# A change to a kernel

A Trainium2 kernel in raw Bass for eight cores. Each change is traced through the code before it is run; then its result is given, and at the end why.

## The inputs

From the reference program:

~~~python
D_MODEL = 1024
BATCH = 2
SEQ = 8192
DEPTH = 2
N_META = 16
CONV_WIDTH = 3
N_HEADS = 16
HEAD_DIM = 64
N_KV_HEADS = 4
Q_PER_KV = N_HEADS // N_KV_HEADS
WINDOW = 128
BLOCK = 128
ROPE_THETA = 10000.0
N_GROUPS = 4
EXPERTS_PER_GROUP = 8
N_EXPERTS = N_GROUPS * EXPERTS_PER_GROUP
TOP_K = 2
D_EXPERT = 256
N_A_LAYERS = DEPTH // 2
N_B_LAYERS = DEPTH - N_A_LAYERS
NORM_EPS = 1e-5
NEG_INF = -1e30
kernel_name = "yoco_shortconv_swa_sink_hier_moe"
def setup_inputs(seed: int = 0) -> dict:
    key = jax.random.key(seed)
    ks = jax.random.split(key, 21)
    D, F, E, G = D_MODEL, D_EXPERT, N_EXPERTS, N_GROUPS
    nrm = lambda k, s, sc: jax.random.normal(k, s, jnp.float32) * sc
    gain = lambda k, s: 1.0 + 0.02 * jax.random.normal(k, s, jnp.float32)
    return {
        "x": nrm(ks[0], (BATCH, SEQ, D), 1.0),
        "meta_tokens": nrm(ks[1], (N_META, D), 1.0),
        "conv_norm_g": gain(ks[2], (N_A_LAYERS, D)),
        "conv_w_in": nrm(ks[3], (N_A_LAYERS, D, 3 * D), D ** -0.5),
        "conv_w": nrm(ks[4], (N_A_LAYERS, CONV_WIDTH, D), CONV_WIDTH ** -0.5),
        "conv_w_out": nrm(ks[5], (N_A_LAYERS, D, D), D ** -0.5),
        "kv_norm_g": gain(ks[6], (D,)),
        "w_kv": nrm(ks[7], (D, 2 * N_KV_HEADS * HEAD_DIM), D ** -0.5),
        "attn_norm_g": gain(ks[8], (N_B_LAYERS, D)),
        "w_q": nrm(ks[9], (N_B_LAYERS, D, N_HEADS * HEAD_DIM), D ** -0.5),
        "w_o": nrm(ks[10], (N_B_LAYERS, N_HEADS * HEAD_DIM, D), (N_HEADS * HEAD_DIM) ** -0.5),
        "sinks": nrm(ks[11], (N_B_LAYERS, N_HEADS), 0.5),
        "ffn_norm_g": gain(ks[12], (DEPTH, D)),
        "router_group_w": nrm(ks[13], (DEPTH, D, G), D ** -0.5),
        "router_group_b": nrm(ks[14], (DEPTH, G), 0.01),
        "router_expert_w": nrm(ks[15], (DEPTH, D, E), D ** -0.5),
        "router_expert_b": nrm(ks[16], (DEPTH, E), 0.01),
        "w_gate": nrm(ks[17], (DEPTH, E, D, F), D ** -0.5),
        "w_up": nrm(ks[18], (DEPTH, E, D, F), D ** -0.5),
        "w_down": nrm(ks[19], (DEPTH, E, F, D), F ** -0.5),
        "final_norm_g": gain(ks[20], (D,)),
    }
~~~

## The kernel

This version passes the check below. Parts that the changes do not touch are left out, as marked.

~~~python
import numpy as np
from contextlib import ExitStack
import concourse.bass as bass
import concourse.mybir as mybir
from concourse.bass_utils import run_bass_kernel_spmd
F32 = mybir.dt.float32
BF16 = mybir.dt.bfloat16
ALU = mybir.AluOpType
AF = mybir.ActivationFunctionType
AX = mybir.AxisListType
D = 1024
NCH = 8
# ... lines 13 to 15 left out
OWN = 2048
TT = HALO + OWN
NKV = TT - 2
NKB = NKV // 128
NE = 32
# ... lines 21 to 26 left out
I32 = mybir.dt.int32
U16 = mybir.dt.uint16
def n_overflow(T):
    top = -(-(T - CAP) // 128)
    best = 0
    for k in range(1, 33):
        if k * (CAP + 1) > 2 * T:
            break
        best = max(best, min(k + (2 * T - k * (CAP + 1)) // 128, k * top))
    return best
CST = {}
NCST = 0
for _k, _n in (("base", 32), ("rest", 32), ("delta", 32), ("turn", 32), ("w4", 4), ("w32", 32), ("thr", 16), ("j", 40), ("i32", 32), ("one32", 32),
               ("p", 1), ("triu", 128)):
    CST[_k] = (NCST, _n)
    NCST += _n
STAGED = [[e for e in range(32) if e % 2 == 0], [e for e in range(32) if e % 3 != 2]]
NOV = [n_overflow(TT - 2), n_overflow(OWN)]
L0_CONV_TILES = [(0, 130)] + [(HALO + TW * k, TW) for k in range(OWN // TW)]
L0_MOE_TILES = [(2, 128)] + [(HALO + TW * k, TW) for k in range(OWN // TW)]
L1_TILES = [(HALO + TW * k, TW) for k in range(OWN // TW)]
def tile_idx(t0):
    return 0 if t0 < HALO else 1 + (t0 - HALO) // TW
class Buf:
    __slots__ = ("name", "w", "r", "bank")
    def __init__(self, name, bank=False):
        self.name = name
        self.bank = bank
# ... lines 55 to 58 left out
class Tracker:
    def __init__(self, nc, es, same_engine_sync=True):
        self.nc = nc
        self.eng = {"pe": nc.tensor, "act": nc.scalar, "dve": nc.vector, "pool": nc.gpsimd, "sp": nc.sync}
        self.sem = {k: es.enter_context(nc.semaphore("s_" + k)) for k in ("pe", "act", "dve", "pool")}
        self.tick = {k: 0 for k in self.sem}
        self.waited = {}
        self.dsem = {}
        self.es = es
        self.same = same_engine_sync
# ... lines 69 to 82 left out
        self.waited[key] = tick
# ... lines 84 to 101 left out
    def op(self, eng, fn, reads=(), writes=(), sig=True):
        self.deps(eng, reads, writes)
        ins = fn(self.eng[eng])
        t = self.tick[eng] + 1
        if sig:
            self.tick[eng] = t
            ins.then_inc(self.sem[eng], 1)
        for b in reads:
            b.r[eng] = t
        for b in writes:
            b.w = (eng, t)
            b.r = {}
        return t
    def new_dsem(self, name):
        if name not in self.dsem:
            self.dsem[name] = [self.es.enter_context(self.nc.semaphore("d_" + name)), 0]
    def dma(self, queue, dsem, items):
        self.new_dsem(dsem)
        for (_, _, reads, writes) in items:
# ... lines 121 to 126 left out
        for (_, _, reads, writes) in items:
# ... lines 128 to 132 left out
    def idma(self, dsem, items):
        self.new_dsem(dsem)
        for (_, _, _, _, _, reads, writes) in items:
            self.deps("pool", reads, writes)
        sem = self.dsem[dsem][0]
        for (o, idx, i, scatter, bound, _, _) in items:
            off = bass.IndirectOffsetOnAxis(ap=idx, axis=0)
            ins = self.eng["pool"].indirect_dma_start(out=o, out_offset=off if scatter else None, in_=i,
                                                      in_offset=None if scatter else off, bounds_check=self.bound(bound), oob_is_err=False)
            ins.then_inc(sem, 16)
            self.dsem[dsem][1] += 16
        cnt = self.dsem[dsem][1]
        for (_, _, _, _, _, reads, writes) in items:
            for b in reads:
                b.r[dsem] = cnt
            for b in writes:
                b.w = (dsem, cnt)
                b.r = {}
# ... lines 151 to 162 left out
def build_program(debug=None):
    nc = bass.Bass("TRN2", target_bir_lowering=False)
    def din(name, shape, dt=F32):
        return nc.dram_tensor(name, list(shape), dt, kind="ExternalInput").ap()
    xT = din("xT", [D, TT])
    gains_d = din("gains", [128, 6, 8])
    ident_d = din("ident", [128, 128])
# ... lines 170 to 175 left out
    wo_d = din("wo", [128, 8192])
# ... lines 177 to 184 left out
    wcat_d = [din("wcat%d" % l, [NE * 128, 6144]) for l in range(2)]
# ... lines 186 to 188 left out
    ys = nc.dram_tensor("ys", [NSLOT, D], I32).ap()
    wst = nc.dram_tensor("wst", [max(len(x) for x in STAGED) * 128, 6144], BF16).ap()
    if debug:
        dbg_h = nc.dram_tensor("dbg_h", [D, TT], F32, kind="ExternalOutput").ap()
    with ExitStack() as es:
        tr = Tracker(nc, es, same_engine_sync=SAME_ENGINE_SYNC)
        _cnt = [0]
        def sb(stack, name, shape, dt):
            _cnt[0] += 1
            return stack.enter_context(nc.sbuf_tensor("sb%d_%s" % (_cnt[0], name), list(shape), dt))
        h = sb(es, "h", [128, NCH, TT], F32)
        hB = [parts("h%d" % i) for i in range(9)]
        gains = sb(es, "gains_sb", [128, 6, 8], F32)
        ident = sb(es, "ident_sb", [128, 128], F32)
        onesb = sb(es, "onesb", [128, 128], BF16)
        epsb = sb(es, "epsb", [128, 1], F32)
        cB = Buf("consts")
        ps = es.enter_context(nc.psum_tensor("psb", [128, 4096], F32))
        psum = [ps[:, 512 * i:512 * (i + 1)] for i in range(8)]
        PB = [Buf("ps%d" % i, bank=True) for i in range(8)]
        def ph(bank, half, n=256, parts=128):
            return psum[bank][0:parts, half * 256: half * 256 + n]
        xT3 = xT.rearrange("(c p) t -> p c t", p=128)
        tr.dma("pool", "xTa", [(h[:, :, 0:HALO], xT3[:, :, 0:HALO], (), hB[0])])
        tr.dma("sp", "init", [
            (gains[:], gains_d[:], (), [cB]),
            (ident[:], ident_d[:], (), [cB]),
        ])
        cst = sb(es, "cst_sb", [128, NCST], F32)
        identb = sb(es, "identb", [128, 128], BF16)
        triu = sb(es, "triu", [128, 128], BF16)
        ones1 = sb(es, "ones1", [128, 128], BF16)
        slot = [sb(es, "slot%d" % i, [128, NKB, 2], I32) for i in range(2)]
        slotw = [sb(es, "slotw%d" % i, [128, NKB, 2], F32) for i in range(2)]
        cnt = [sb(es, "cnt%d" % i, [128, 32], F32) for i in range(2)]
# ... lines 224 to 228 left out
        def ynew():
            ysB.append(Buf("ys%d" % len(ysB)))
            return ysB[-1]
        esrow = sb(es, "esrow", [128, 512], BF16)
        esB = Buf("esrow")
        arena = sb(es, "arena", [128, 4, 6144], BF16)
        arB = [Buf("arena%d" % i) for i in range(24)]
        def AR(a, b):
            return arB[a // 1024:-(-b // 1024)]
        def slotB(p):
            return AR(p * 6144, (p + 1) * 6144)
        flat = arena[:, :, :].rearrange("p a b -> p (a b)")
        o_rx = [sb(es, "o_rx%d" % i, [128, NOV[i]], I32) for i in range(2)]
        o_rw = [sb(es, "o_rw%d" % i, [128, NOV[i]], I32) for i in range(2)]
        ovB = [Buf("ovf%d" % i) for i in range(2)]
        tr.dma("sp", "init", [(cst[:], cst_d[:], (), [cB])])
        def cc(k):
            a, n = CST[k]
            return cst[:, a:a + n]
        c_base, c_rest, c_delta, c_turn, c_w4, c_w32, c_thr, c_j, c_i32, c_one32, c_p = [
            cc(k) for k in ("base", "rest", "delta", "turn", "w4", "w32", "thr", "j", "i32", "one32", "p")]
        tr.op("dve", lambda e: e.tensor_copy(out=identb[:], in_=ident[:]), reads=[cB], writes=[cB])
        tr.op("dve", lambda e: e.tensor_copy(out=triu[:], in_=cc("triu")), reads=[cB], writes=[cB])
        tr.op("dve", lambda e: e.memset(ones1[:], 1.0), writes=[cB])
        tr.op("dve", lambda e: e.memset(onesb[:], 1.0 / D), writes=[cB])
        tr.op("dve", lambda e: e.memset(epsb[:], EPS), writes=[cB])
        def rmsnorm_stages(st, t0, n, gi, out_fn, xnB, scratch):
# ... lines 256 to 263 left out
            def SS(lo_, hi_):
                for c in range(lo_, hi_):
                    k = c % len(sq)
                    tr.op("pe", lambda e: e.matmul(ph(bank, 0, n), lhsT=onesb[:], rhs=sq[k][:, :n],
                                                   start=(c == 0), stop=(c == NCH - 1)),
                          reads=[sqB[k], cB], writes=[PB[bank]], sig=(c % 4 == 3))
            def RS():
                tr.op("act", lambda e: e.activation(out=rstd[:, :n], in_=ph(bank, 0, n), func=AF.Ln,
                                                    bias=epsb[:, 0:1], scale=1.0),
                      reads=[cB, PB[bank]], writes=[tB])
                tr.op("act", lambda e: e.activation(out=rstd[:, :n], in_=rstd[:, :n], func=AF.Exp, scale=-0.5),
                      reads=[], writes=[tB])
            def XN():
                for c in range(NCH):
                    tr.op("dve", lambda e: e.scalar_tensor_tensor(out=out_fn(c), in0=h[:, c, t0:t0 + n],
                                                                  scalar=gains[:, gi, c:c + 1], in1=rstd[:, :n],
                                                                  op0=ALU.mult, op1=ALU.mult),
                          reads=[hb[c], tB, cB], writes=[xnB[c]])
# ... lines 282 to 296 left out
        wstB = [Buf("wst%d" % i) for i in range(2 * max(len(x) for x in STAGED))]
        stB = [Buf("stq%d" % i) for i in range(4)]
        def stage(l, i):
            k, hf = i // 2, i % 2
            e = STAGED[l][k]
            tr.dma("pool", "st%d" % (i % 4), [(wst[k * 128:(k + 1) * 128, hf * 3072:(hf + 1) * 3072],
                                               wcat_d[l][e * 128:(e + 1) * 128, hf * 3072:(hf + 1) * 3072], (), [wstB[i], stB[i % 4]])])
        def stage_upto(l, n):
            while staged[l] < min(n, 2 * len(STAGED[l])):
# ... lines 306 to 308 left out
        def load_w(l, e, more=()):
            p = e % 3
            more = list(more)
            if e in STAGED[l]:
                k = STAGED[l].index(e)
                tr.dma("sp", "wb%d" % p, [(arena[:, p, :], wst[k * 128:(k + 1) * 128, :], wstB[2 * k:2 * k + 2], slotB(p) + more)])
                return
            tr.dma("pool", "we%d" % p, [(arena[:, p, :], wcat_d[l][e * 128:(e + 1) * 128, :], (), slotB(p) + more)])
        WE = ("wb0", "wb1", "wb2", "we0", "we1", "we2")
        def phase_conv():
            with ExitStack() as st_:
# ... lines 320 to 343 left out
                def SINKS():
# ... lines 345 to 348 left out
                    tr.dma("pool", "zero", [(xs[0:32 * CAP, :].rearrange("(a p) d -> p a d", p=128),
                                           zrow[:].bitcast(U16).unsqueeze(1).to_broadcast([128, 32 * CAP // 128, D]), [zB], xsB)])
# ... lines 351 to 367 left out
                NT = len(tiles)
# ... lines 369 to 431 left out
                seq = [(ti, j) for ti in range(NT) for j in range(NCH)]
# ... lines 433 to 501 left out
        def dispatch(l, ti, S, b_ss, b_rt, apart=False):
# ... lines 503 to 510 left out
            def XN(lo_, hi_):
                for c in range(lo_, hi_):
                    tr.op("dve", lambda e: e.scalar_tensor_tensor(out=x32[:, c, :n], in0=h[:, c, t0:t0 + n],
                                                                  scalar=gains[:, gi, c:c + 1], in1=rstd[:, :n],
                                                                  op0=ALU.mult, op1=ALU.mult),
                          reads=[hb[c], tB, cB], writes=[x32B[c]])
# ... lines 517 to 521 left out
            def V(fn, r, w, more_r=(), more_w=()):
                tr.op("dve", fn, reads=[rB[k] for k in r.split()] + [cB] + list(more_r), writes=[rB[k] for k in w.split()] + list(more_w))
            A = lambda fn, r, w: tr.op("act", fn, reads=[rB[k] for k in r.split()], writes=[rB[k] for k in w.split()])
            T = lambda k: S[k][:, 0:nb, :]
            bc = lambda ap, w: ap.to_broadcast([128, nb, w])
            row = lambda ap, w: ap.unsqueeze(1).to_broadcast([128, nb, w])
            def ROUTE():
                for c in range(NCH):
                    tr.op("pe", lambda e: e.matmul(ps[0:36, b_rt * 512:b_rt * 512 + n], lhsT=S["wr"][:, c, :], rhs=x32[:, c, :n],
                                                   start=(c == 0), stop=(c == NCH - 1)),
                          reads=[x32B[c], S["rB"]], writes=[PB[b_rt]], sig=(c == NCH - 1))
# ... lines 533 to 535 left out
            def LOGITS():
                for b in range(nb):
                    tr.op("pe", lambda e: e.transpose(out=ps[:, b_rt * 512 + 64 * b:b_rt * 512 + 64 * b + 36],
                                                      in_=S["lgT"][:, 128 * b:128 * b + 128], identity=ident[0:36, 0:36]),
                          reads=[S["lgTB"], cB], writes=[PB[b_rt]], sig=(b == nb - 1))
                tr.op("dve", lambda e: e.tensor_tensor(
                    out=T("lg"), in0=ps[:, b_rt * 512:b_rt * 512 + 64 * nb].rearrange("p (b x) -> p b x", b=nb)[:, :, 0:36],
                    in1=row(S["rb"][:], 36), op=ALU.add),
# ... lines 544 to 558 left out
            def PICK_group(gl, el):
                V(lambda e: e.tensor_reduce(out=T("gmax"), in_=gl, axis=AX.X, op=ALU.max), "lg", "gmax")
                V(lambda e: e.tensor_tensor(out=T("gm"), in0=gl, in1=bc(T("gmax"), 4), op=ALU.is_ge), "lg gmax", "gm")
                V(lambda e: e.tensor_tensor(out=T("gsh"), in0=gl, in1=bc(T("gmax"), 4), op=ALU.subtract), "lg gmax", "gsh")
                V(lambda e: e.tensor_tensor(out=T("gm"), in0=T("gm"), in1=row(c_w4, 4), op=ALU.mult), "gm", "gm")
                V(lambda e: e.tensor_reduce(out=T("tm"), in_=T("gm"), axis=AX.X, op=ALU.max), "gm", "tm")
                V(lambda e: e.tensor_tensor(out=T("gm"), in0=T("gm"), in1=bc(T("tm"), 4), op=ALU.is_equal), "gm tm", "gm")
                V(lambda e: e.tensor_scalar(out=T("gm"), in0=T("gm"), scalar1=-1.0, scalar2=1e30,
                                            op0=ALU.add, op1=ALU.mult), "gm", "gm")
                V(lambda e: e.tensor_tensor(out=T("em").rearrange("p b (g x) -> p b g x", g=4),
                                            in0=el.rearrange("p b (g x) -> p b g x", g=4),
                                            in1=T("gm").unsqueeze(3).to_broadcast([128, nb, 4, 8]), op=ALU.add), "lg gm", "em")
            def PICK_top(s_, v_):
                V(lambda e: e.tensor_reduce(out=T(v_), in_=T("em"), axis=AX.X, op=ALU.max), "em", v_)
                V(lambda e: e.tensor_tensor(out=T(s_), in0=T("em"), in1=bc(T(v_), 32), op=ALU.is_ge), "em " + v_, s_)
                V(lambda e: e.tensor_tensor(out=T(s_), in0=T(s_), in1=row(c_w32, 32), op=ALU.mult), s_, s_)
                V(lambda e: e.tensor_reduce(out=T("tm"), in_=T(s_), axis=AX.X, op=ALU.max), s_, "tm")
                V(lambda e: e.tensor_tensor(out=T(s_), in0=T(s_), in1=bc(T("tm"), 32), op=ALU.is_equal), s_ + " tm", s_)
                if s_ == "sel1":
                    V(lambda e: e.scalar_tensor_tensor(out=T("em"), in0=T("sel1"), scalar=-1e30, in1=T("em"),
                                                       op0=ALU.mult, op1=ALU.add), "sel1 em", "em")
            def PICK_sum():
                V(lambda e: e.tensor_tensor(out=S["selb"][:, 0:nb, :], in0=T("sel1"), in1=T("sel2"), op=ALU.add), "sel1 sel2", "selb")
                V(lambda e: e.tensor_tensor(out=T("dv"), in0=T("v2"), in1=T("v1"), op=ALU.subtract), "v1 v2", "dv")
            def PICK_weights():
                V(lambda e: e.tensor_reduce(out=T("gsum"), in_=T("gsh"), axis=AX.X, op=ALU.add), "gsh", "gsum")
                V(lambda e: e.scalar_tensor_tensor(out=T("den"), in0=T("dv"), scalar=1.0, in1=T("gsum"),
                                                   op0=ALU.add, op1=ALU.mult), "dv gsum", "den")
                V(lambda e: e.reciprocal(out=slotw[l][:, blk0:blk0 + nb, 0:1], in_=T("den")), "den", "", (), [swB[l][ti]])
                V(lambda e: e.tensor_tensor(out=slotw[l][:, blk0:blk0 + nb, 1:2], in0=slotw[l][:, blk0:blk0 + nb, 0:1],
                                            in1=T("dv"), op=ALU.mult), "dv", "", [swB[l][ti]], [swB[l][ti]])
            def ROWS(b):
                def go():
                    q = (blk0 + b) % S["nxr"]
                    pv = ps[:, b_rt * 512:b_rt * 512 + 512].bitcast(BF16)
                    for c in range(NCH):
                        tr.op("pe", lambda e: e.transpose(out=pv[:, c * 128:(c + 1) * 128], in_=xnb[:, c, 128 * b:128 * b + 128],
                                                          identity=identb[:]),
                              reads=[xnbB[c // 4], cB], writes=[PB[b_rt]], sig=(c == NCH - 1))
# ... lines 598 to 600 left out
            def PLACE():
                base = b_rt * 512
                selb = S["selb"]
                for b in range(nb):
                    for b2 in range(b + 1):
                        tr.op("pe", lambda e: e.matmul(ps[:, base + 32 * b:base + 32 * b + 32],
                                                       lhsT=(triu if b2 == b else ones1)[:], rhs=selb[:, b2, :],
                                                       start=(b2 == 0), stop=(b2 == b)),
                              reads=[rB["selb"], cB], writes=[PB[b_rt]], sig=False)
                for b in range(nb):
                    tr.op("pe", lambda e: e.matmul(ps[:, base + 64:base + 96], lhsT=ones1[:], rhs=selb[:, b, :],
                                                   start=(b == 0), stop=(b == nb - 1)),
                          reads=[rB["selb"], cB], writes=[PB[b_rt]], sig=(b == nb - 1))
                V(lambda e: e.tensor_tensor(out=T("pos"), in0=ps[:, base:base + 32 * nb].rearrange("p (b x) -> p b x", b=nb),
                                            in1=row(cnt[l][:], 32), op=ALU.add), "", "pos", [cntB[l], PB[b_rt]])
                V(lambda e: e.tensor_tensor(out=cnt[l][:], in0=ps[:, base + 64:base + 96], in1=cnt[l][:], op=ALU.add),
                  "", "", [cntB[l], PB[b_rt]], [cntB[l]])
            def SLOTS():
                V(lambda e: e.tensor_tensor(out=T("tt"), in0=T("pos"), in1=row(c_turn, 32), op=ALU.mult), "pos", "tt")
                V(lambda e: e.tensor_tensor(out=T("tt"), in0=T("tt"), in1=row(c_delta, 32), op=ALU.add), "tt", "tt")
                V(lambda e: e.scalar_tensor_tensor(out=T("tt"), in0=T("pos"), scalar=float(CAP), in1=T("tt"),
                                                   op0=ALU.is_ge, op1=ALU.mult), "pos tt", "tt")
                V(lambda e: e.tensor_tensor(out=T("val"), in0=T("pos"), in1=row(c_base, 32), op=ALU.add), "pos", "val")
                V(lambda e: e.tensor_tensor(out=T("val"), in0=T("val"), in1=T("tt"), op=ALU.add), "val tt", "val")
                V(lambda e: e.scalar_tensor_tensor(out=T("tt"), in0=T("pos"), scalar=128.0, in1=row(c_rest, 32),
                                                   op0=ALU.is_ge, op1=ALU.mult), "pos", "tt")
                V(lambda e: e.tensor_tensor(out=T("val"), in0=T("val"), in1=T("tt"), op=ALU.add), "val tt", "val")
            def SEND():
                for k, s_ in enumerate(("sel1", "sel2")):
                    V(lambda e: e.tensor_tensor(out=T("tt"), in0=T("val"), in1=T(s_), op=ALU.mult), "val " + s_, "tt")
                    V(lambda e: e.tensor_reduce(out=S["sf"][:, 0:nb, k:k + 1], in_=T("tt"), axis=AX.X, op=ALU.add), "tt", "sf")
                V(lambda e: e.tensor_copy(out=slot[l][:, blk0:blk0 + nb, :], in_=S["sf"][:, 0:nb, :]), "sf", "", (), [slB[l][ti]])
                for b in range(nb):
                    q = (blk0 + b) % S["nxr"]
                    tr.idma("sc%d" % q, [(xs[:], slot[l][:, blk0 + b, k:k + 1], S["xr"][q][:].bitcast(U16), True, NSLOT - 1,
                                          [S["xrB"][q], slB[l][ti]], [xsB[q]]) for k in range(2)])
            nop = [lambda: None] if apart else []
            rows = [ROWS(b) for b in range(nb)]
            SQ0, SS0, SQ1, SS1, _ = nst
            if len(S["ns"][0]) == NCH:
                head = [lambda: (SQ0(), SQ1())] + nop + [lambda: (SS0(), SS1())]
            else:
                head = [SQ0, lambda: (SS0(), SQ1()), SS1]
            place = [lambda: PICK(3), PLACE] if apart else [lambda: (PICK(3), PLACE())]
            return (head + [lambda: XN(0, 4), lambda: (XN(4, 8), XNB())] + nop
                    + ([ROUTE, LGT] if apart else [lambda: (ROUTE(), LGT())]) + [lambda: (LOGITS(), PICK(0), rows[0]()), lambda: (PICK(1), [f_() for f_ in rows[1:]]), lambda: PICK(2)]
                    + place + [SLOTS, SEND])
        o_g = sb(es, "o_g", [128, 32, 16], F32)
        o_t = {k: sb(es, "o_" + k, [128, n], F32) for k, n in
               (("nov", 32), ("cum", 32), ("le", 32), ("lc", 32), ("ej", 1), ("cp", 1), ("bj", 1), ("cn", 1), ("up", 1), ("v", 4), ("t", NOV[0]))}
        def overflow_setup(l, bank):
            J = NOV[l]
            O, oB = o_t, ovB[l]
            V = lambda fn, more=(): tr.op("dve", fn, reads=[oB, cB, cntB[l]] + list(more), writes=[oB])
            a = lambda k: O[k][:]
            t = O["t"][:, 0:J]
            V(lambda e: e.tensor_tensor(out=o_g[:], in0=cnt[l][:].unsqueeze(2).to_broadcast([128, 32, 16]),
                                        in1=c_thr.unsqueeze(1).to_broadcast([128, 32, 16]), op=ALU.is_gt))
            V(lambda e: e.tensor_reduce(out=a("nov"), in_=o_g[:], axis=AX.X, op=ALU.add))
            V(lambda e: e.tensor_tensor_scan(out=a("cum"), data0=c_one32, data1=a("nov"), initial=0.0, op0=ALU.mult, op1=ALU.add))
            V(lambda e: e.tensor_tensor(out=a("le"), in0=a("cum"), in1=c_p.to_broadcast([128, 32]), op=ALU.is_le))
            V(lambda e: e.tensor_reduce(out=a("ej"), in_=a("le"), axis=AX.X, op=ALU.add))
            V(lambda e: e.tensor_tensor(out=a("lc"), in0=a("le"), in1=a("cum"), op=ALU.mult))
            V(lambda e: e.tensor_reduce(out=a("cp"), in_=a("lc"), axis=AX.X, op=ALU.max))
            V(lambda e: e.tensor_tensor(out=a("le"), in0=c_i32, in1=a("ej").to_broadcast([128, 32]), op=ALU.is_equal))
            V(lambda e: e.tensor_tensor(out=a("lc"), in0=a("le"), in1=cnt[l][:], op=ALU.mult))
            V(lambda e: e.tensor_reduce(out=a("cn"), in_=a("lc"), axis=AX.X, op=ALU.add))
            V(lambda e: e.tensor_tensor(out=a("bj"), in0=c_p, in1=a("cp"), op=ALU.subtract))
            V(lambda e: e.tensor_scalar(out=a("bj"), in0=a("bj"), scalar1=128.0, scalar2=0.0, op0=ALU.mult, op1=ALU.add))
            V(lambda e: e.tensor_scalar(out=a("up"), in0=a("ej"), scalar1=16.0, scalar2=-2.0, op0=ALU.is_ge, op1=ALU.mult))
            v = lambda k: O["v"][:, k:k + 1]
            V(lambda e: e.tensor_scalar(out=v(0), in0=a("up"), scalar1=1.0, scalar2=1.0, op0=ALU.mult, op1=ALU.add))
            V(lambda e: e.tensor_tensor(out=v(1), in0=a("bj"), in1=v(0), op=ALU.mult))
            V(lambda e: e.scalar_tensor_tensor(out=v(1), in0=a("ej"), scalar=float(OVROWS), in1=v(1), op0=ALU.mult, op1=ALU.add))
            V(lambda e: e.scalar_tensor_tensor(out=v(1), in0=a("up"), scalar=float(15 * OVROWS + 1) / 2, in1=v(1), op0=ALU.mult, op1=ALU.add))
            V(lambda e: e.tensor_tensor(out=v(2), in0=a("cn"), in1=a("bj"), op=ALU.subtract))
            V(lambda e: e.tensor_scalar(out=v(3), in0=a("ej"), scalar1=128.0, scalar2=0.0, op0=ALU.mult, op1=ALU.add))
            for k in range(4):
                tr.op("pe", lambda e: e.transpose(out=psum[bank][:, 128 * k:128 * k + 128], in_=v(k).to_broadcast([128, 128]), identity=ident[:]),
                      reads=[oB, cB], writes=[PB[bank]], sig=(k == 3))
            c = lambda k: psum[bank][:, 128 * k:128 * k + J]
            pb = [PB[bank]]
            V(lambda e: e.tensor_scalar(out=t, in0=c(2), scalar1=-float(CAP), scalar2=c_p, op0=ALU.add, op1=ALU.is_le), pb)
            V(lambda e: e.scalar_tensor_tensor(out=t, in0=t, scalar=float(1 << 20), in1=c(1), op0=ALU.mult, op1=ALU.add), pb)
            V(lambda e: e.tensor_scalar(out=t, in0=t, scalar1=float(32 * CAP), scalar2=0.0, op0=ALU.add, op1=ALU.add))
            V(lambda e: e.scalar_tensor_tensor(out=t, in0=c(0), scalar=c_p, in1=t, op0=ALU.mult, op1=ALU.add), pb)
            V(lambda e: e.tensor_copy(out=o_rx[l][:], in_=t))
            V(lambda e: e.tensor_scalar(out=t, in0=c(3), scalar1=c_p, scalar2=0.0, op0=ALU.add, op1=ALU.add), pb)
            V(lambda e: e.tensor_copy(out=o_rw[l][:], in_=t))
        def phase_moe(l, tiles, final_gi=None):
            with ExitStack() as st_:
                NB = sum(n // 128 for (_, n) in tiles)
                T2 = CAP - 128
                NW, NXO, NXT = 3, 5, 5
                J = NOV[l]
                w = [arena[:, i, :] for i in range(NW)]
                wB = [slotB(i) for i in range(NW)]
                wo1 = sb(st_, "wov", [128, 6144], BF16)
                wo = [wo1[:, :], arena[:, 3, :]]
                woB = [[Buf("wov")], slotB(3)]
# ... lines 701 to 704 left out
                for i in range(2):
                    tr.op("pool", lambda e: e.memset(wo[i], 0.0), writes=woB[i])
                O = {"rx": o_rx[l], "rw": o_rw[l], "B": ovB[l]}
                with ExitStack() as s2:
# ... lines 709 to 727 left out
                    def load_x(e):
                        p = e % 3
                        if e % 4 == 0:
                            g, q = e // 4, (e // 4) % 2
                            tr.dma("sp", "xh%d" % q, [(xh[q][:].bitcast(U16), xs[4096 + g * 128:4096 + (g + 1) * 128, :], xsB, [xhB[q]])])
                        tr.dma("sp", "xg%d" % p, [(xg[p][:].bitcast(U16), xs[e * 128:(e + 1) * 128, :], xsB, [xgB[p]])])
                    def load_xo(j):
                        p = j % NXO
                        tr.idma("xo%d" % p, [(xo[p][:].bitcast(U16), O["rx"][:, ovcol[j]:ovcol[j] + 1], xs[:], False, NSLOT - 1, xsB + [O["B"]], [xoB[p]])])
                    def load_wo(j):
                        p = j % 2
                        tr.idma("wo%d" % p, [(wo[p], O["rw"][:, ovcol[j]:ovcol[j] + 1], wcat_d[l][:], False, NE * 128 - 1, [O["B"]], woB[p])])
                    for e in range(3):
                        load_x(e)
                    seq = []
                    done = 0
                    half = (J + 1) // 2
                    ovcol = [i // 2 + (half if i % 2 else 0) for i in range(J)]
                    for e in range(NE):
                        seq.append(("m", e))
                        want = -(-(e - 1) * J // (NE - 2)) if e > 1 else 0
                        while done < min(want, J):
                            seq.append(("o", done))
                            done += 1
                    def of(k):
                        kind, i = seq[k]
                        if kind == "m":
                            return i, CAP, w[i % NW], wB[i % NW], xT[i % NXT], xTB[i % NXT]
                        return i, 128, wo[i % 2], woB[i % 2], xU[i % 3], xUB[i % 3]
                    def turn(src, sB):
# ... lines 758 to 760 left out
                        for c in range(NCH):
                            tr.op("pe", lambda e: e.transpose(out=pv[:, c * 128:(c + 1) * 128], in_=src[:, c * 128:(c + 1) * 128],
                                                              identity=identb[:]),
                                  reads=[sB, cB], writes=[PB[b]], sig=(c == NCH - 1))
                        return b, pv.rearrange("p (c x) -> p c x", c=NCH)
                    def take(eng, out, in_, oB, b):
                        if eng == "act":
                            tr.op("act", lambda e: e.activation(out=out, in_=in_, func=AF.Copy), reads=[PB[b]], writes=[oB])
                        else:
                            tr.op("dve", lambda e: e.tensor_copy(out=out, in_=in_), reads=[PB[b]], writes=[oB])
                    def XT(k):
                        kind, i = seq[k]
                        if kind == "o":
                            b, pv = turn(xo[i % NXO], xoB[i % NXO])
                            take("dve", xU[i % 3][:], pv, xUB[i % 3][0], b)
                            if i + NXO < J:
                                load_xo(i + NXO)
                            return
                        if i % 4 == 0:
                            g = i // 4
                            b, pv = turn(xh[g % 2], xhB[g % 2])
                            for r in range(4):
                                s = (i + r) % NXT
                                take("act" if r % 2 else "dve", xT[s][:, :, 128:CAP], pv[:, :, 32 * r:32 * r + 32], xTB[s][1], b)
                        b, pv = turn(xg[i % 3], xgB[i % 3])
                        take("act", xT[i % NXT][:, :, 0:128], pv, xTB[i % NXT][0], b)
                        if i + 3 < NE:
                            load_x(i + 3)
                    def GU(k):
                        i, n, w_, wB_, x_, xB_ = of(k)
                        s = k % 2
                        for q in range(4):
                            bank = 2 + q // 2
                            f = q % 2
                            for c in range(NCH):
                                col = (q // 2) * 2048 + c * 256 + f * 128
                                tr.op("pe", lambda e: e.matmul(ps[:, bank * 512 + f * n:bank * 512 + (f + 1) * n],
                                                               lhsT=w_[:, col:col + 128], rhs=x_[:, c, 0:n],
                                                               start=(c == 0), stop=(c == NCH - 1)),
                                      reads=wB_ + xB_, writes=[PB[bank]], sig=(c == NCH - 1))
# ... lines 801 to 803 left out
                        tr.op("dve", lambda e: e.tensor_tensor(out=hd[s][:, :, 0:n], in0=v(3), in1=sil[s][:, :, 0:n], op=ALU.mult),
                              reads=[silB[s], PB[3]], writes=[hdB[s]])
                    def DN(k):
                        kind, i = seq[k]
# ... lines 808 to 810 left out
                        for (a, b, bank) in parts:
                            for f in range(2):
                                for half in range(2):
                                    col = 4096 + f * 1024 + half * 512
                                    tr.op("pe", lambda e: e.matmul(ps[0:b - a, (bank + half) * 512:(bank + half + 1) * 512],
                                                                   lhsT=hd[s][:, f, a:b], rhs=w_[:, col:col + 512],
                                                                   start=(f == 0), stop=(f == 1)),
                                          reads=wB_ + [hdB[s]], writes=[PB[bank + half]], sig=(f == 1))
                        y2 = lambda bank, m: ps[0:m, bank * 512:bank * 512 + 1024]
                        p = i % 2
                        if kind == "m":
                            tr.op("dve", lambda e: e.tensor_copy(out=ym[p][:], in_=y2(4, 128)), reads=[PB[4], PB[5]], writes=[ymB[p]])
                            tr.op("act", lambda e: e.activation(out=yh[p][:], in_=y2(6, T2), func=AF.Copy),
                                  reads=[PB[6], PB[7]], writes=[yhB[p]])
                            tr.dma("sp", "ym%d" % p, [(ys[i * 128:(i + 1) * 128, :], ym[p][:].bitcast(I32), [ymB[p]], [ynew()])])
                            tr.dma("sp", "yh%d" % p, [(ys[4096 + i * T2:4096 + (i + 1) * T2, :], yh[p][:].bitcast(I32), [yhB[p]],
                                                       [ynew()])])
                            if i + NW < NE:
                                load_w(l, i + NW)
                        else:
                            tr.op("act", lambda e: e.activation(out=yo[p][:], in_=y2(6, 128), func=AF.Copy),
                                  reads=[PB[6], PB[7]], writes=[yoB[p]])
                            if i + 2 < J:
                                load_wo(i + 2)
                            tr.idma("yo%d" % p, [(ys[:], O["rx"][:, ovcol[i]:ovcol[i] + 1], yo[p][:].bitcast(I32), True, NSLOT - 1,
                                                  [yoB[p], O["B"]], [ynew()])])
                    K = len(seq)
                    XT(0)
                    XT(1)
                    GU(0)
                    overflow_setup(l, 7)
                    for j in range(2):
                        load_xo(j)
                        load_wo(j)
                    for j in range(2, NXO):
                        load_xo(j)
                    last_ov = max(j for j in range(J) if j % 2)
                    for k in range(K):
                        if k + 1 < K:
                            GU(k + 1)
                        if k + 2 < K:
                            XT(k + 2)
                        DN(k)
                        if l == 0 and seq[k] == ("m", 29):
                            tr.dma("pool", "wk", [(flat[:, 12288:14336], wk_d[:], (), AR(12288, 14336))])
                            tr.dma("pool", "wv", [(flat[:, 14336:16384], wv_d[:], (), AR(14336, 16384))])
                            tr.dma("pool", "wq0", [(flat[:, 16384:18432], wq_d[:, 0:2048], (), AR(16384, 18432))])
                        if l == 0 and seq[k] == ("o", last_ov):
                            tr.dma("pool", "wq1", [(flat[:, 18432:24576], wq_d[:, 2048:8192], (), AR(18432, 24576))])
                    tr.barrier(skip=("wk", "wv", "wq0", "wq1"))
                if l == 0:
                    return
                finish(tiles, final_gi)
        def finish(tiles, final_gi):
            with ExitStack() as s2:
# ... lines 866 to 872 left out
                NB, NT = len(blks), len(tiles)
# ... lines 874 to 877 left out
                def GATHER(b):
# ... lines 879 to 881 left out
                    tr.idma("ya%d" % p, [(y1[p].bitcast(I32), slot[1][:, b, 0:1], ys[:], False, NSLOT - 1, ysB + [slB[1][b // 2]], [y1B[p]])])
                    tr.idma("yb%d" % p, [(y2[p].bitcast(I32), slot[1][:, b, 1:2], ys[:], False, NSLOT - 1, ysB + [slB[1][b // 2]], [y2B[p]])])
                def MIX(b):
# ... lines 885 to 887 left out
                    tr.op("dve", lambda e: e.scalar_tensor_tensor(out=y1[p], in0=y2[p], scalar=slotw[1][:, b, 1:2], in1=y1[p],
                                                                  op0=ALU.mult, op1=ALU.add),
                          reads=[y2B[p], swB[1][b // 2]], writes=[y1B[p]])
                def TURN(b):
                    p = b % R
                    for hf in range(2):
                        bank = 2 * (b % 3) + hf
                        for c4 in range(4):
                            c = hf * 4 + c4
                            tr.op("pe", lambda e: e.transpose(out=psum[bank][:, c4 * 128:(c4 + 1) * 128], in_=y1[p][:, c * 128:(c + 1) * 128],
                                                              identity=ident[:]),
                                  reads=[y1B[p], cB], writes=[PB[bank]], sig=(c4 == 3))
                    GATHER(b + R)
                def ADD(b):
                    tb = blks[b]
                    hb = hB[tile_idx(tb)]
                    for hf in range(2):
                        bank = 2 * (b % 3) + hf
                        tr.op("dve", lambda e: e.tensor_tensor(
                            out=h[:, hf * 4:hf * 4 + 4, tb:tb + 128], in0=psum[bank][:, :].rearrange("p (c x) -> p c x", c=4),
                            in1=h[:, hf * 4:hf * 4 + 4, tb:tb + 128], op=ALU.add),
# ... lines 909 to 925 left out
                def at(k, pr, fn):
                    plan.setdefault(k, []).append((pr, len(plan.get(k, [])), fn))
# ... lines 928 to 945 left out
        def phase_stream():
            with ExitStack() as st_:
                tiles = L0_MOE_TILES
                NT = len(tiles)
# ... lines 950 to 970 left out
                def GATHER(b):
# ... lines 972 to 974 left out
                    tr.idma("ya%d" % p, [(y1[p][:].bitcast(I32), slot[0][:, b, 0:1], ys[:], False, NSLOT - 1, ysB + [slB[0][(b + 1) // 2]], [y1B[p]])])
                    tr.idma("yb%d" % p, [(y2[p][:].bitcast(I32), slot[0][:, b, 1:2], ys[:], False, NSLOT - 1, ysB + [slB[0][(b + 1) // 2]], [y2B[p]])])
# ... lines 977 to 987 left out
                tr.dma("pool", "tab", [(vsink[:], vsink_d[:], (), [tabB]), (mask[:], mask_d[:], (), [tabB])])
# ... lines 989 to 1018 left out
                def ZADD(b, hf):
# ... lines 1020 to 1022 left out
                    for c4 in range(4):
                        c = hf * 4 + c4
                        tr.op("pe", lambda e: e.transpose(out=psum[6][:, c4 * 128:(c4 + 1) * 128], in_=y1[p][:, c * 128:(c + 1) * 128],
                                                          identity=ident[:]),
# ... lines 1027 to 1137 left out
                def OPROJ(ti, jo):
# ... lines 1139 to 1141 left out
                    for c in range(NCH):
                        tr.op("pe", lambda e: e.matmul(ph(5, half, n), lhsT=wo3[:, c, jo * 128:(jo + 1) * 128], rhs=OT[ti % 2][:, c, :n],
                                                       start=(c == 0), stop=(c == NCH - 1)),
                              reads=woB_ + OB[ti % 2][c // 2], writes=[PB[5]], sig=(c == NCH - 1))
                    tr.op("dve", lambda e: e.tensor_tensor(out=h[:, jo, t0:t0 + n], in0=ph(5, half, n), in1=h[:, jo, t0:t0 + n], op=ALU.add),
                          reads=[hb[jo], PB[5]], writes=[hb[jo]])
                plan = {}
                def at(k, pr, fn):
                    plan.setdefault(k, []).append((pr, len(plan.get(k, [])), fn))
                P = 8
                at(5, 8, lambda: tr.dma("pool", "wo", [(flat[:, 4096 * i:4096 * i + 4096], wo_d[:, 4096 * i:4096 * i + 4096], (),
                                                        AR(4096 * i, 4096 * i + 4096)) for i in range(2)]))
                for ti in range(NT):
# ... lines 1155 to 1174 left out
                    if end:
                        at(k0 + 20, 9, lambda: load_w(1, 2))
                        at(k0 + 28, 9, lambda: load_w(1, 0))
# ... lines 1178 to 1184 left out
                load_w(1, 1, x32B)
# ... lines 1186 to 1220 left out
def _o_rows():
    rows = []
    for c8 in range(8):
        g, i = c8 // 2, c8 % 2
        for hd in (4 * g + i, 4 * g + 2 + i):
            rows.append(hd * 64 + np.arange(64))
    return np.concatenate(rows)
def prep_shared(inp):
    f = lambda a: np.ascontiguousarray(a, dtype=np.float32)
    S = {}
    g6 = np.stack([inp["conv_norm_g"][0], inp["ffn_norm_g"][0], inp["kv_norm_g"], inp["attn_norm_g"][0],
                   inp["ffn_norm_g"][1], inp["final_norm_g"]])
    S["gains"] = f(g6.reshape(6, 8, 128).transpose(2, 0, 1))
    S["ident"] = np.eye(128, dtype=np.float32)
# ... lines 1235 to 1239 left out
    half = lambda hf: np.concatenate([g * 64 + hf * 32 + np.arange(32) for g in range(4)])
    S["wk"] = lay(wk[:, np.concatenate([half(0), half(1)])])
    S["wv"] = lay(wv)
    qa = np.concatenate([np.concatenate([(4 * g + i) * 64 + hf * 32 + np.arange(32) for g in range(4)])
                         for i in range(4) for hf in range(2)])
    S["wq"] = lay(inp["w_q"][0][:, qa])
    S["wo"] = lay(inp["w_o"][0][_o_rows(), :])
    sk = inp["sinks"][0]
    S["sinkrow"] = f(np.repeat(sk.reshape(4, 4), 128, axis=1))
    vs = np.zeros((128, 128), np.float32)
    vs[:, 64:] = 1.0
    S["vsink"] = vs
    k = np.arange(128)[:, None]
    q = np.arange(128)[None, :]
    S["mask"] = f(np.concatenate([np.where(k > q, 0.0, -30000.0), np.where(k <= q, 0.0, -30000.0)], axis=1))
    S["wr"] = f(np.concatenate([inp["router_group_w"], inp["router_expert_w"]], axis=2))
    rb = np.concatenate([inp["router_group_b"], inp["router_expert_b"]], axis=1)
    S["rb"] = f(np.broadcast_to(rb[:, None, :], (2, 128, 36)))
    for l in range(2):
        wg = inp["w_gate"][l].reshape(NE, 8, 128, 256).transpose(0, 2, 1, 3).reshape(NE * 128, 2048)
        wu = inp["w_up"][l].reshape(NE, 8, 128, 256).transpose(0, 2, 1, 3).reshape(NE * 128, 2048)
        wd = inp["w_down"][l].reshape(NE, 2, 128, D).transpose(0, 2, 1, 3).reshape(NE * 128, 2048)
        S["wcat%d" % l] = f(np.concatenate([wg, wu, wd], axis=1))
    cst = np.zeros((128, NCST), np.float32)
    def put(key, v):
        a, n = CST[key]
        cst[:, a:a + n] = v
    e32 = np.arange(32, dtype=np.float32)
    rest = 4096 + e32 * (CAP - 128) - 128 - e32 * 128
    put("base", e32[None] * 128)
    put("rest", rest[None])
    down = e32 >= 16
    put("turn", np.where(down, -2.0, 0.0)[None])
    first = 32 * CAP + np.where(down, (e32 - 16) * OVROWS + OVROWS - 1 + CAP, e32 * OVROWS - CAP)
    put("delta", (first - e32 * 128 - rest)[None])
    put("w4", 4.0 - np.arange(4, dtype=np.float32)[None])
    put("w32", 32.0 - e32[None])
    put("thr", (CAP + 128.0 * np.arange(16, dtype=np.float32))[None])
    put("j", np.arange(40, dtype=np.float32)[None])
    put("i32", e32[None])
    put("one32", 1.0)
    put("p", np.arange(128, dtype=np.float32)[:, None])
    put("triu", np.triu(np.ones((128, 128), np.float32), 1))
    S["cst"] = cst
    return S
def prep_core(inp, b, c):
    P0 = NMETA + c * OWN - HALO
    hfull = np.concatenate([inp["meta_tokens"].astype(np.float32), inp["x"][b]], axis=0)
    pos = P0 + np.arange(TT)
    rows = np.zeros((TT, D), np.float32)
    ok = pos >= 0
    rows[ok] = hfull[pos[ok]]
    C = {"xT": np.ascontiguousarray(rows.T)}
    half = 32
    inv = (10000.0 ** (-np.arange(half, dtype=np.float32) / half)).astype(np.float32)
    tp = pos[2:].astype(np.float32)
    ang = tp[None, :] * inv[np.arange(128) % 32][:, None]
    C["cos"] = np.cos(ang).astype(np.float32)
    C["sin"] = np.sin(ang).astype(np.float32)
    kpos = pos[2:].reshape(NKB, 128).T
    C["kbias"] = np.where(kpos >= 0, 1.0, 0.0).astype(np.float32)
    return C
_NC_CACHE = {}
def kernel(**inputs):
    inp = {k: np.asarray(v) for k, v in inputs.items()}
    S = prep_shared(inp)
    in_maps = []
    for core in range(8):
# ... lines 1308 to 1310 left out
        in_maps.append(m)
# ... lines 1312 to 1314 left out
    out = np.empty((2, SEQ, D), np.float32)
    for core in range(8):
# ... lines 1317 to 1319 left out
~~~

## The check

Each version is built for the chip and then run in the instruction-level simulator with its race detector on. The run must end, and the outputs must be finite and agree with the reference within bounds. A version can fail by a data race, a semaphore race, a deadlock, NaN or inf, wrong values, a read of memory that it has not written, or a refusal by the build. The simulator fills memory that was never written with NaN and refuses most reads of bytes that still belong to an earlier tile.

## Change 1, to the kernel above

~~~diff
--- before.py
+++ after.py
@@ -37,7 +37,7 @@
 CST = {}
 NCST = 0
 for _k, _n in (("base", 32), ("rest", 32), ("delta", 32), ("turn", 32), ("w4", 4), ("w32", 32), ("thr", 16), ("j", 40), ("i32", 32), ("one32", 32),
-               ("p", 1), ("triu", 128)):
+               ("cop0", 32), ("cop1", 32), ("dir0", 32), ("dir1", 32), ("p", 1), ("triu", 128)):
     CST[_k] = (NCST, _n)
     NCST += _n
 STAGED = [[e for e in range(32) if e % 2 == 0], [e for e in range(32) if e % 3 != 2]]
@@ -240,6 +240,7 @@
         flat = arena[:, :, :].rearrange("p a b -> p (a b)")
         o_rx = [sb(es, "o_rx%d" % i, [128, NOV[i]], I32) for i in range(2)]
         o_rw = [sb(es, "o_rw%d" % i, [128, NOV[i]], I32) for i in range(2)]
+        o_rc = [sb(es, "o_rc%d" % i, [128, NOV[i]], I32) for i in range(2)]
         ovB = [Buf("ovf%d" % i) for i in range(2)]
         tr.dma("sp", "init", [(cst[:], cst_d[:], (), [cB])])
         def cc(k):
@@ -645,9 +646,9 @@
             return (head + [lambda: XN(0, 4), lambda: (XN(4, 8), XNB())] + nop
                     + ([ROUTE, LGT] if apart else [lambda: (ROUTE(), LGT())]) + [lambda: (LOGITS(), PICK(0), rows[0]()), lambda: (PICK(1), [f_() for f_ in rows[1:]]), lambda: PICK(2)]
                     + place + [SLOTS, SEND])
-        o_g = sb(es, "o_g", [128, 32, 16], F32)
+        o_g = sb(es, "o_g", [128, 32, 16], BF16)
         o_t = {k: sb(es, "o_" + k, [128, n], F32) for k, n in
-               (("nov", 32), ("cum", 32), ("le", 32), ("lc", 32), ("ej", 1), ("cp", 1), ("bj", 1), ("cn", 1), ("up", 1), ("v", 4), ("t", NOV[0]))}
+               (("nov", 32), ("cum", 32), ("le", 32), ("lc", 32), ("ej", 1), ("cp", 1), ("bj", 1), ("cn", 1), ("up", 1), ("v", 5), ("t", NOV[0]))}
         def overflow_setup(l, bank):
             J = NOV[l]
             O, oB = o_t, ovB[l]
@@ -674,11 +675,16 @@
             V(lambda e: e.scalar_tensor_tensor(out=v(1), in0=a("ej"), scalar=float(OVROWS), in1=v(1), op0=ALU.mult, op1=ALU.add))
             V(lambda e: e.scalar_tensor_tensor(out=v(1), in0=a("up"), scalar=float(15 * OVROWS + 1) / 2, in1=v(1), op0=ALU.mult, op1=ALU.add))
             V(lambda e: e.tensor_tensor(out=v(2), in0=a("cn"), in1=a("bj"), op=ALU.subtract))
-            V(lambda e: e.tensor_scalar(out=v(3), in0=a("ej"), scalar1=128.0, scalar2=0.0, op0=ALU.mult, op1=ALU.add))
-            for k in range(4):
-                tr.op("pe", lambda e: e.transpose(out=psum[bank][:, 128 * k:128 * k + 128], in_=v(k).to_broadcast([128, 128]), identity=ident[:]),
-                      reads=[oB, cB], writes=[PB[bank]], sig=(k == 3))
-            c = lambda k: psum[bank][:, 128 * k:128 * k + J]
+            for k, tab in ((3, "dir%d" % l), (4, "cop%d" % l)):
+                V(lambda e: e.tensor_tensor(out=a("lc"), in0=a("le"), in1=cc(tab), op=ALU.mult))
+                V(lambda e: e.tensor_reduce(out=v(k), in_=a("lc"), axis=AX.X, op=ALU.add))
+            V(lambda e: e.tensor_scalar(out=a("up"), in0=a("ej"), scalar1=float(NE), scalar2=float(1 << 20), op0=ALU.is_ge, op1=ALU.mult))
+            V(lambda e: e.tensor_tensor(out=O["v"][:, 3:5], in0=O["v"][:, 3:5], in1=a("up").to_broadcast([128, 2]), op=ALU.add))
+            for k in range(5):
+                tr.op("pe", lambda e: e.transpose(out=psum[bank][:, 64 * k:64 * k + J], in_=v(k)[0:J].to_broadcast([J, 128]),
+                                                  identity=ident[0:J, 0:J]),
+                      reads=[oB, cB], writes=[PB[bank]], sig=(k == 4))
+            c = lambda k: psum[bank][:, 64 * k:64 * k + J]
             pb = [PB[bank]]
             V(lambda e: e.tensor_scalar(out=t, in0=c(2), scalar1=-float(CAP), scalar2=c_p, op0=ALU.add, op1=ALU.is_le), pb)
             V(lambda e: e.scalar_tensor_tensor(out=t, in0=t, scalar=float(1 << 20), in1=c(1), op0=ALU.mult, op1=ALU.add), pb)
@@ -687,6 +693,8 @@
             V(lambda e: e.tensor_copy(out=o_rx[l][:], in_=t))
             V(lambda e: e.tensor_scalar(out=t, in0=c(3), scalar1=c_p, scalar2=0.0, op0=ALU.add, op1=ALU.add), pb)
             V(lambda e: e.tensor_copy(out=o_rw[l][:], in_=t))
+            V(lambda e: e.tensor_scalar(out=t, in0=c(4), scalar1=c_p, scalar2=0.0, op0=ALU.add, op1=ALU.add), pb)
+            V(lambda e: e.tensor_copy(out=o_rc[l][:], in_=t))
         def phase_moe(l, tiles, final_gi=None):
             with ExitStack() as st_:
                 NB = sum(n // 128 for (_, n) in tiles)
@@ -736,7 +744,9 @@
                         tr.idma("xo%d" % p, [(xo[p][:].bitcast(U16), O["rx"][:, ovcol[j]:ovcol[j] + 1], xs[:], False, NSLOT - 1, xsB + [O["B"]], [xoB[p]])])
                     def load_wo(j):
                         p = j % 2
-                        tr.idma("wo%d" % p, [(wo[p], O["rw"][:, ovcol[j]:ovcol[j] + 1], wcat_d[l][:], False, NE * 128 - 1, [O["B"]], woB[p])])
+                        q = ovcol[j]
+                        tr.idma("wo%d" % p, [(wo[p], O["rw"][:, q:q + 1], wcat_d[l][:], False, NE * 128 - 1, [O["B"]], woB[p]),
+                                             (wo[p], o_rc[l][:, q:q + 1], wst[:], False, len(STAGED[l]) * 128 - 1, [O["B"]] + wstB, woB[p])])
                     for e in range(3):
                         load_x(e)
                     seq = []
@@ -1278,6 +1288,9 @@
     put("j", np.arange(40, dtype=np.float32)[None])
     put("i32", e32[None])
     put("one32", 1.0)
+    for l in range(2):
+        put("cop%d" % l, np.array([128.0 * STAGED[l].index(e) if e in STAGED[l] else float(1 << 20) for e in range(NE)], np.float32)[None])
+        put("dir%d" % l, np.array([float(1 << 20) if e in STAGED[l] else 128.0 * e for e in range(NE)], np.float32)[None])
     put("p", np.arange(128, dtype=np.float32)[:, None])
     put("triu", np.triu(np.ones((128, 128), np.float32), 1))
     S["cst"] = cst
~~~

### Trace

1. The hunks, in order.
- H1: four 32-column tables `cop0`, `cop1`, `dir0`, `dir1` enter `CST`; `cst` grows by 128 columns.
- H2: new I32 tensors `o_rc[0..1]`, shape `[128, NOV[i]]`, tracked under `ovB`.
- H3: `o_g` becomes BF16; `o_t["v"]` gets 5 columns.
- H4: `v(3)` and `v(4)` come from table lookups through `le`, `lc`, `up`; five transposes of `[J, 128]` into `psum[7]` at columns `64 * k`.
- H5: `o_rc[l]` is written from `c(4)` through `t`.
- H6: `load_wo` issues two gathers into `wo[p]` on semaphore `wo%d`, the second from `wst`.
- H7: the host fills the tables.

2. H1, H7. `put` and `cc` both look up offsets in `CST`, so the shift of `p` and `triu` is consistent. The declaration of `cst_d` is left out. `cst` gains 512 bytes per partition, `o_g` loses 32·16·2 = 1024, and `o_rc` adds 4·NOV bytes each, so SBUF does not grow.

3. H3. `o_g` holds `is_gt` results, 0 or 1, exact in bf16. The reduce writes fp32 `nov`, at most 16. Nothing is lost.

4. H4, lookup. Is `le` still the one-hot of `ej`? Its last write is `out=a("le"), in0=c_i32, in1=a("ej")..., op=ALU.is_equal`, and nothing later overwrites it. `lc` is free after `cn`. `up` is last read in the `v(1)` line, before the new overwrite. Every `V` reads and writes `oB`, and the tensors are chained as before.
- l = 0, ej = 4 (staged, index 2): v3 = 2^20, v4 = 256.
- l = 0, ej = 5: v3 = 640, v4 = 2^20.
- ej = 32 (unused slot): `le` is all zero, `up` = 2^20, so v3 = v4 = 2^20.
Adding the partition number keeps everything below 2^24, exact in fp32.

5. H4, transposes. The input is `[J, 128]`, the identity `[J, J]`, and the output `[128, J]` in fp32, the same form as `LOGITS` with 36 turned round. Does J fit in 64 columns? CAP is left out, but `T2 = CAP - 128`, the slice `128:CAP` filled from `32 * r:32 * r + 32`, and four experts per 128 rows of `xh` give CAP = 160. For T = TT − 2 = 2176, top = 16 and the value k + (4352 − 161k)//128 runs: k = 1 gives min(33, 16) = 16; k = 2 gives 2 + 31 = 33 against 32, so 32; k = 3 gives 3 + 30 = 33; k = 4 gives 4 + 28 = 32. So J = 33 for layer 0 and less for layer 1. The last range ends at 256 + 33 = 289 < 512, with no overlap. Each transpose overwrites, and `c(k)` reads exactly the written columns. `sig=(k == 4)` sits on the last transpose.

6. H2, H5. `o_rc[l][:]` is written whole by a `V` that updates `oB`. `load_wo` lists `O["B"]` = `ovB[l]` among its reads, and the first call follows `overflow_setup(l, 7)`. The index read is ordered.

7. H6, values. Exactly one of the two indices is in range for a used slot. In layer 0 the `wst` bound is 16·128 − 1 = 2047, and the largest index is 15·128 + 127 = 2047. In layer 1, `STAGED[1]` has 22 experts, the bound is 2815, and `wst` has 22·128 rows. With `oob_is_err=False` the out-of-range rows are meant to be skipped, which leaves memset zeros or earlier finite weights for unused slots. The matching `rx` rows are out of range too, so nothing is scattered from them.

8. H6, source `wst[:]`. Has every staged row been written? `load_w` reads `wst` rows under `wstB`, and the new gather waits on all of `wstB`, as traced so far. The calls of `stage_upto` are left out. In layer 0, rows 2048 to 2815 may be unwritten, but the bound 2047 keeps the gather off them. Whether staging for layer 1 starts during `phase_moe(0)` cannot be read; the printed part of `phase_moe` has no such call, and a later `stage` writes `wstB[i]`, which now records this read.

9. H6, the two gathers against each other. `idma` first runs `self.deps("pool", reads, writes)` for all items, then issues both `indirect_dma_start` calls, and only afterwards sets `b.w`. So no wait lies between them. First trip: j = 0, p = 0, q = 0; both wait on the memset of `wo[0]`, gather A writes `wo[0]` and adds 16 to `d_wo0`, gather B names the same `wo[0]` and adds 16; the matmuls wait for 32. For j = 1, p = 1, q = 17, the destination is `arena[:, 3, :]`. The last trip, j = 32, has p = 0 and the same pair. Both descriptors name the same 128 × 6144 bf16 destination as a direct access pattern.

10. Does anything order them? The Trainium skill, in DMA: Bandwidth & Descriptors, states that two DMAs through the same queue are not ordered and that only a wait on the first's completion semaphore orders them. `ins.then_inc(sem, 16)` is followed directly by the next issue. The existing pair in `SEND` also writes without a wait, but it is a scatter whose rows differ by index, while here the direct side is shared, so that pair does not close the question.

11. Do both actually write? By step 4, in each slot one gather has all 128 indices at 2^20 or more, beyond its bound. If skipped rows write nothing, the real bytes have one writer. If the check takes the direct destination pattern as the written region, or if out-of-range rows are filled, two unordered writes hit `wo[p]` on the first call. The passing code depends on skipped rows staying harmless, not on their being unrecorded: a single gather under `woB[p]` is ordered either way. On what a skipped gather row does, the Trainium skill does not say. What is printed is two writes declared to one buffer with no semaphore between them.

12. Semaphore. `d_wo%d` now counts 32 per call. Readers wait on the final `cnt`, which needs both gathers complete. The next call on the same p waits for the readers in `DN`, which waited on that count, so no earlier value is ambiguous.

13. Legality. The gather from `wst` is bf16 to bf16 on GpSimd; the cast gather from `wcat_d` is unchanged. The new VectorE instruction on `c(4)` has one PSUM input.

14. Weighing. Lookup, transposes, bounds and waits close. The open fault is the unordered pair of gathers into `wo[p]`, issued in every `load_wo` call from j = 0 of layer 0, on every schedule. A pass remains possible if fully skipped rows count as no write. The forecast is a data race on `wo[0]`.

Verdict before the run: it fails with a data race (chance of passing: 42 in 100).

### Result

The version failed with a data race.

~~~text
RaceCondition: Single-core race (core 0)
WRITE(sb94_wov) without proper synchronization with prior op WRITE(sb94_wov) that updates d_wo0 to 16, but this WRITE only waited on d_wo0 >= 0. Both are SDMA packets (numbered per (queue, engine) ring, over the whole run, in the order their producers registered them): prior is packets on SWDGE queue 0 (qPoolDynamic) engines 0,1,2,3,4,5,6,7,8,9,10,11,12,13,14,15 (#94 on engine 0); current is packets on SWDGE queue 0 (qPoolDynamic) engines 0,1,2,3,4,5,6,7,8,9,10,11,12,13,14,15 (#95 on engine 0): same ring (engine 0), but no packet from #94 up to (not including) #95 carries DMB or WB, and a bit  [cut]
Prior Instruction I-5986 :  PL DMACopy out=[dt.bfloat16@sb94_wov_set:[[6144, 128], [1, 6144]]] in=[dt.float32@wcat0_set:[[6144, 4096], [1, 6144]], dt.int32@sb20_o_rw0_set:[[33, 128], [1, 1]], R[Pool_val_4095_5984]] queue=qPoolDynamic mode=Copy oob_is_err=False cce_op=AluOpType.bypass single_packet=False ant_dge_precooked=False  update:S[d_wo0]+=16
Current Instruction I-5989 :  PL DMACopy out=[dt.bfloat16@sb94_wov_set:[[6144, 128], [1, 6144]]] in=[dt.bfloat16@wst_set:[[6144, 2816], [1, 6144]], dt.int32@sb22_o_rc0_set:[[33, 128], [1, 1]], R[Pool_val_2047_5987]] queue=qPoolDynamic mode=Copy oob_is_err=False cce_op=AluOpType.bypass single_packet=False ant_dge_precooked=False  update:S[d_wo0]+=16
~~~

## Trying a fix

Steps 9 and 10 found this fault. I-5986 from `wcat0` and I-5989 from `wst` both write `sb94_wov`; the second waited only for `d_wo0 >= 0`, not the first's 16. The message is cut after "and a bit". Separate `idma` calls make the second wait.

~~~diff
--- before.py
+++ after.py
@@ -746,6 +746,6 @@
                         p = j % 2
                         q = ovcol[j]
-                        tr.idma("wo%d" % p, [(wo[p], O["rw"][:, q:q + 1], wcat_d[l][:], False, NE * 128 - 1, [O["B"]], woB[p]),
-                                             (wo[p], o_rc[l][:, q:q + 1], wst[:], False, len(STAGED[l]) * 128 - 1, [O["B"]] + wstB, woB[p])])
+                        tr.idma("wo%d" % p, [(wo[p], O["rw"][:, q:q + 1], wcat_d[l][:], False, NE * 128 - 1, [O["B"]], woB[p])])
+                        tr.idma("wo%d" % p, [(wo[p], o_rc[l][:, q:q + 1], wst[:], False, len(STAGED[l]) * 128 - 1, [O["B"]] + wstB, woB[p])])
                     for e in range(3):
                         load_x(e)
~~~

The first call records `b.w = (dsem, cnt)`, so `deps` of the second likely makes Pool wait for the full first count before issuing. Matmuls then wait for 32, and skipped rows leave the first gather's data. The wait rests only on a transfer already issued, so no cycle arises. The risks are the left-out `deps` body, unseen staging calls for `wst`, and a value fault in the tables that the race hid. A pass is likely. Chance of passing: 86 in 100.

The patched version passed the check.

The run confirms that separate `idma` calls satisfy the check, and that the staging reads and tables which the race had hidden also pass; it was not run on a chip. The patch cures the fault and keeps both gathers. It gives up their overlap: Pool waits for the first before it issues the second or any later work. The forecast relied on the left-out body of `deps`. No other printed place needs mending.

## Why change 1 failed

The rule comes from the Trainium skill, DMA: Bandwidth & Descriptors: sharing a queue or engine does not order two DMAs, and the order a kernel has is a wait on the first one's completion semaphore. Before the change each gather call had one item, so `deps` ran before every write of `wo[p]`. The two scatters in `SEND` likely pass because their indices select different rows of `xs`.

Harm on a chip is unsettled: by the code at least one gather per call has every index past its bound, and whether its rows write decides it.

The trace in hindsight. The forecast was right. Step 9 decided it by reading the order inside `idma`, and step 10 supplied the rule; both hold. The result settles step 11's doubt for the checker only: both gathers count as writes of `sb94_wov` although one has all indices out of range. The message confirms J = 33, the bounds 2047 and 4095, and the 2816 rows of `wst`. Step 5 inferred CAP = 160 around left-out lines; steps 2 and 8 rested on the left-out `cst_d` declaration and `stage_upto` calls, and step 7 assumed out-of-range rows are skipped. The failing run stopped at the first pair of gathers; the patched version ran to the end, so the staging that step 8 could not read passes the check too. The trace named no second fault, and none showed.

To carry over. When a second DMA is added to a batched call that resolves dependencies for all items before issuing any, check whether one item writes bytes that another item of the call writes or reads, such as the same direct destination. Indices pushed out of bounds to make one of them idle did not keep the race detector from counting both as writes.
